# A change to a kernel

A Trainium2 kernel in Tile. Each change is traced through the code before it is run; then its result is given, and at the end why.

## The inputs

From the reference program:

~~~python
D_MODEL = 1024
BATCH = 1
SEQ = 512
DEPTH = 2
HEAD_DIM = 64
ATTN_WIDTH = D_MODEL // 2
CONV_WIDTH = D_MODEL - ATTN_WIDTH
N_ATTN_HEADS = ATTN_WIDTH // HEAD_DIM
N_CONV_GROUPS = CONV_WIDTH // HEAD_DIM
IN_PROJ_WIDTH = 3 * ATTN_WIDTH + 3 * CONV_WIDTH
CONV_K = 3
ROPE_DIM = HEAD_DIM // 4
ROPE_THETA = 500000.0
DILATED_BRANCHES = ((128, 1), (512, 4), (2048, 16))
FFN_HIDDEN = ((8 * D_MODEL // 3 + 255) // 256) * 256
RMS_EPS = 1e-6
NEG_INF = -1e30
kernel_name = "hybrid_dilated_attn_shortconv_encoder"
_drawn_inputs = setup_inputs
def setup_inputs(seed: int = 0) -> dict:
    key = jax.random.key(seed)
    ks = jax.random.split(key, 16)
    f32 = jnp.float32
    def gain(k, shape):
        return 1.0 + 0.02 * jax.random.normal(k, shape, f32)
    x = jax.random.normal(ks[0], (BATCH, SEQ, D_MODEL), f32)
    offsets = jax.random.randint(ks[1], (BATCH, 1), 0, 1024, dtype=jnp.int32)
    positions = (jnp.arange(SEQ, dtype=jnp.int32)[None, :] + offsets).astype(jnp.int32)
    return {
        "x": x,
        "positions": positions,
        "pre_mix_norm": gain(ks[2], (DEPTH, D_MODEL)),
        "w_in": jax.random.normal(ks[3], (DEPTH, D_MODEL, IN_PROJ_WIDTH), f32) * D_MODEL ** -0.5,
        "conv_w": jax.random.normal(ks[4], (DEPTH, CONV_K, CONV_WIDTH), f32) * CONV_K ** -0.5,
        "attn_out_norm": gain(ks[5], (DEPTH, ATTN_WIDTH)),
        "conv_out_norm": gain(ks[6], (DEPTH, CONV_WIDTH)),
        "w_out": jax.random.normal(ks[7], (DEPTH, D_MODEL, D_MODEL), f32) * D_MODEL ** -0.5,
        "post_mix_norm": gain(ks[8], (DEPTH, D_MODEL)),
        "pre_ffn_norm": gain(ks[9], (DEPTH, D_MODEL)),
        "w_gate_up": jax.random.normal(ks[10], (DEPTH, D_MODEL, 2 * FFN_HIDDEN), f32) * D_MODEL ** -0.5,
        "w_down": jax.random.normal(ks[11], (DEPTH, FFN_HIDDEN, D_MODEL), f32) * FFN_HIDDEN ** -0.5,
        "post_ffn_norm": gain(ks[12], (DEPTH, D_MODEL)),
    }
def setup_inputs(seed=0):
    import zlib
    import numpy as np
    out = dict(_drawn_inputs(seed))
    spreads = {}
    factors = {'attn_out_norm': 3.064, 'conv_out_norm': 3.359, 'post_ffn_norm': 3.426}
    for name, (base, spread) in spreads.items():
        noise = np.random.default_rng([zlib.crc32(name.encode()), seed]).standard_normal(out[name].shape)
        drawn = base * np.exp(spread * noise) if base else spread * noise
        out[name] = __import__('jax').numpy.asarray(drawn.astype(out[name].dtype))
    for name, factor in factors.items():
        out[name] = (out[name] * factor).astype(out[name].dtype)
    return out
~~~

## The kernel

This version passes the check below. Lines that stand in the diff are not repeated here, as marked.

~~~python
from contextlib import ExitStack
import numpy as np
import concourse.bass as bass
import concourse.tile as tile
from concourse import mybir
from concourse._compat import with_exitstack
from concourse.masks import make_identity
F32 = mybir.dt.float32
F32R = mybir.dt.float32r
I32 = mybir.dt.int32
AF = mybir.ActivationFunctionType
ALU = mybir.AluOpType
PSUM = bass.MemoryType.PSUM
P = 128
S = 512
D = 1024
DEPTH = 2
NT = S // P
KT = D // P
FFN = 2816
# ... lines 21 to 29 stand in the diff
    rest = two_pi
    for _ in range(2):
        m, e = np.frexp(rest)
        p = np.ldexp(np.floor(np.ldexp(m, 11)), int(e) - 11)
        parts.append(float(p))
        rest -= p
    parts.append(float(np.float32(rest)))
    return parts
@with_exitstack
def encoder(ctx: ExitStack, tc: tile.TileContext, x, pos, freqs, mask, cols, rows, w, out):
    nc = tc.nc
    cpool = ctx.enter_context(tc.tile_pool(name="cpool", bufs=1))
    sb = ctx.enter_context(tc.tile_pool(name="sb", bufs=1))
    ps = ctx.enter_context(tc.tile_pool(name="ps", bufs=1, space=PSUM))
    uid = [0]
    def nm(base):
        uid[0] += 1
        return f"{base}_{uid[0]}"
    def big(shape, dt=F32):
        return sb.tile(shape, dt, tag="big", bufs=12, name=nm("big"))
    def tmp(shape, dt=F32):
        return sb.tile(shape, dt, tag="tmp", bufs=4, name=nm("tmp"))
    def mid(shape, dt=F32):
# ... lines 53 to 60 stand in the diff
        nc.sync.dma_start(xt, x[t * P:(t + 1) * P, :])
        x_sb.append(xt)
    def load_row(l, i):
        g = sb.tile([P, D], F32, tag="gain", bufs=2, name=nm("gain"))
        nc.scalar.dma_start(g, rows[l, i].partition_broadcast(P))
        return g
    gain0 = load_row(0, 0)
    ident = cpool.tile([P, P], F32, tag="ident", name="ident")
    make_identity(nc, ident)
    col_sb = cpool.tile([P, DEPTH, 20], F32, tag="cols", name="col_sb")
    nc.scalar.dma_start(col_sb, cols)
    pos_sb = cpool.tile([P, NT], I32, tag="pos", name="pos_sb")
    nc.scalar.dma_start(pos_sb, pos)
    frq_sb = cpool.tile([P, 8], F32, tag="frq", name="frq_sb")
    nc.scalar.dma_start(frq_sb, freqs.partition_broadcast(P))
    mask_sb = cpool.tile([P, 896], F32, tag="mask", name="mask_sb")
# ... lines 77 to 96 stand in the diff
        nc.tensor.matmul(o, sl, mh, start=False, stop=stop)
    def rsqrt_mean(s0, s1, n, k):
        v = small(k)
        if s1 is None:
            nc.vector.tensor_scalar(v, s0, n * EPS, None, op0=ALU.add)
        else:
            nc.vector.tensor_scalar(v, s0, s1, n * EPS, op0=ALU.add, op1=ALU.add)
        yi = small(k, I32)
        nc.vector.tensor_scalar(yi, v.bitcast(I32), 1, None, op0=ALU.logical_shift_right)
        y = small(k)
        nc.vector.tensor_scalar(y.bitcast(I32), yi, -1.0, float(0x5F3759DF), op0=ALU.mult, op1=ALU.add)
        for it in range(3):
            f = float(n) ** 0.5 if it == 2 else 1.0
            t = small(k)
            if k == 1:
                nc.vector.scalar_tensor_tensor(t, y, v, y, op0=ALU.mult, op1=ALU.mult)
            else:
                nc.vector.tensor_mul(t, y, y)
                nc.vector.tensor_mul(t, t, v)
            nc.vector.tensor_scalar(t, t, -0.5 * f, 1.5 * f, op0=ALU.mult, op1=ALU.add)
            y2 = small(k)
            nc.vector.tensor_mul(y2, y, t)
# ... lines 119 to 133 stand in the diff
            hi = hT[0][g][:, :, t * P:(t + 1) * P]
# ... lines 135 to 155 stand in the diff
        for t in range(NT):
            nc.vector.tensor_scalar(ang[:, t, :], frq_sb, posf[:, t:t + 1], None, op0=ALU.mult)
        a = ang.rearrange("p t f -> p (t f)")
        k = small(32)
        kc = small(32)
        nc.vector.tensor_scalar(k, a, float(1.0 / (2 * np.pi)), MAGIC, op0=ALU.mult, op1=ALU.add)
        nc.vector.tensor_scalar(k, k, -MAGIC, None, op0=ALU.add)
        nc.vector.tensor_scalar(kc, k, 1.0 / 2048.0, MAGIC, op0=ALU.mult, op1=ALU.add)
        nc.vector.tensor_scalar(kc, kc, -MAGIC, 2048.0, op0=ALU.add, op1=ALU.mult)
        nc.vector.tensor_sub(k, k, kc)
        parts = _pi_parts()
        for c in parts:
            for kk in (kc, k):
                nc.vector.scalar_tensor_tensor(a, kk, -c, a, op0=ALU.mult, op1=ALU.add)
        nc.vector.tensor_scalar(k, a, float(1.0 / (2 * np.pi)), MAGIC, op0=ALU.mult, op1=ALU.add)
        nc.vector.tensor_scalar(k, k, -MAGIC, None, op0=ALU.add)
        for c in parts:
# ... lines 173 to 185 stand in the diff
            nc.gpsimd.memset(nat, 1.0 - which)
            src = sn if which else cs
            for hd in range(2):
                lo8 = nat[:, :, hd * 64:hd * 64 + 8]
                hi8 = nat[:, :, hd * 64 + 8:hd * 64 + 16]
                if which:
                    nc.vector.tensor_scalar(lo8, src, -1.0, None, op0=ALU.mult)
# ... lines 193 to 199 stand in the diff
            nc.scalar.copy(tab, b)
            tabs.append(tab)
        return tabs
    SWAP = [(i + 8) % 16 if i < 16 else i for i in range(32)]
    def rope_split(acc, tabs, hi, lo):
        a = tmp([P, S])
        s = tmp([P, S])
        nc.vector.tensor_mul(a, acc, tabs[0])
        nc.vector.stream_shuffle(s, acc, SWAP)
        nc.vector.tensor_mul(s, s, tabs[1])
# ... lines 210 to 249 stand in the diff
        nc.scalar.activation(hi, src, AF.Copy, scale=gcol)
        nc.vector.scalar_tensor_tensor(lo, src, gcol, hi.bitcast(F32), op0=ALU.mult, op1=ALU.subtract)
        if idx == 0:
            nc.scalar.activation(sq, src, AF.Square)
        else:
# ... lines 255 to 260 stand in the diff
        nc.vector.tensor_mul(z, c, u)
        y = tmp([P, S])
        nc.vector.tensor_scalar(y, z, tap[:, 1:2], None, op0=ALU.mult)
        nc.vector.scalar_tensor_tensor(y[:, 1:], z[:, :S - 1], tap[:, 0:1], y[:, 1:], op0=ALU.mult, op1=ALU.add)
# ... lines 265 to 314 stand in the diff
                    held["u", i] = t
                else:
# ... lines 317 to 371 stand in the diff
            return acth[m // 2][:, m % 2, 0, :], acth[m // 2][:, m % 2, 1, :]
        def split(m, src):
# ... lines 374 to 383 stand in the diff
                nc.vector.tensor_mul(sg, accs[1], sg)
                split(m, sg)
            else:
# ... lines 387 to 444 stand in the diff
    for l in range(DEPTH):
        wi = w_in[l].reshape(KT, P, 3072)
# ... lines 447 to 456 stand in the diff
            order += [1536 + i * P, 2560 + i * P, 2048 + i * P]
        for k in range(6):
            chunks.append(two(order[2 * k], order[2 * k + 1]))
        wo = w_out[l].reshape(2, 4, P, 2, 512)
        for f in range(2):
            for c in range(2):
                chunks.append(wo[c, :, :, f, :].transpose(1, 0, 2).reshape(P, 2048))
        wg = w_gate_up[l].reshape(KT, P, 2, MT, P)
        for m in range(MT):
            chunks.append(wg[:, :, :, m, :].transpose(1, 0, 2, 3).reshape(P, 2048))
        wd = w_down[l].reshape(MT, P, 2, 512).transpose(2, 0, 1, 3).reshape(2 * MT, P, 512)
        for c in range(11):
            chunks.append(wd[4 * c:4 * c + 4].transpose(1, 0, 2).reshape(P, 2048))
        for c in chunks:
            out[n] = c
            n += 1
    return out
def _columns(attn_out_norm, conv_out_norm, conv_w):
    out = np.empty((P, DEPTH, 20), np.float32)
    for l in range(DEPTH):
        out[:, l, C_ATT:C_ATT + 4] = attn_out_norm[l].reshape(4, P).T
        out[:, l, C_CNV:C_CNV + 4] = conv_out_norm[l].reshape(4, P).T
        out[:, l, C_TAP:C_TAP + 12] = conv_w[l].reshape(3, 4, P).transpose(2, 1, 0).reshape(P, 12)
    return out
def _mask_table():
    d = np.arange(896)[None, :] - 384 - np.arange(P)[:, None]
    a = np.abs(d)
    c = (a <= 64).astype(int) + ((a <= 256) & (d % 4 == 0)) + (d % 16 == 0)
    t = np.full(d.shape, -1e30)
    t[c > 0] = 8.0 * np.log(c[c > 0])
    return t.astype(np.float32)
def kernel(**inputs):
    import concourse.bacc as _bacc
    from concourse.bass_utils import run_bass_kernel_spmd as _run
    a = {k: np.ascontiguousarray(np.asarray(v)) for k, v in inputs.items()}
    arrays = {
        "in_x": a["x"].reshape(S, D),
        "in_pos": np.ascontiguousarray(a["positions"].reshape(NT, P).T),
        "in_freqs": np.power(np.float32(500000.0), -np.arange(0, 16, 2, dtype=np.float32) / np.float32(16)),
        "in_mask": _mask_table(),
        "in_cols": _columns(a["attn_out_norm"], a["conv_out_norm"], a["conv_w"]),
        "in_rows": np.stack([a["pre_mix_norm"], a["post_mix_norm"], a["pre_ffn_norm"], a["post_ffn_norm"]], axis=1),
        "in_w": _weight_chunks(a["w_in"], a["w_out"], a["w_gate_up"], a["w_down"]),
    }
    nc = _bacc.Bacc("TRN2", target_bir_lowering=False, num_devices=1)
    args = [nc.dram_tensor(k, v.shape, mybir.dt.from_np(v.dtype), kind="ExternalInput").ap() for k, v in arrays.items()]
    args.append(nc.dram_tensor("out_0_dram", (S, D), F32, kind="ExternalOutput").ap())
    with tile.TileContext(nc) as tc:
        encoder(tc, *args)
    r = _run(nc, [arrays], core_ids=[0])
    return r.results[0]["out_0_dram"].reshape(1, S, D)
~~~

## The check

Each version is built for the chip and then run in the instruction-level simulator with its race detector on. The run must end, and the outputs must be finite and agree with the reference within bounds. A version can fail by a data race, a semaphore race, a deadlock, NaN or inf, wrong values, a read of memory that it has not written, or a refusal by the build. The simulator fills memory that was never written with NaN and refuses most reads of bytes that still belong to an earlier tile. Tile gives a tile its slot at its first write; tiles of one tag take their slots in the order in which the code first writes them, while other ready work may be reordered; a deadlock over slots is found when the kernel is built.

## Change 1, to the kernel above

~~~diff
--- before.py
+++ after.py
@@ -21,9 +21,11 @@
 MT = FFN // P
 NCHUNK = 49
 EPS = 1e-6
-NCOL = 36
 MAGIC = 12582912.0
 C_ATT, C_CNV, C_TAP = 0, 4, 8
+RAW_AHEAD, LOOK, WBUFS = 1, 3, 4
+NDIRECT = 6
+PACE = (1,)
 def _pi_parts():
     two_pi = 2.0 * np.pi
     parts = []
@@ -53,8 +55,8 @@
         return sb.tile(shape, dt, tag="mid", bufs=3, name=nm("mid"))
     def small(n, dt=F32):
         return sb.tile([P, n], dt, tag="small", bufs=24, name=nm("small"))
-    def bank(tag="acc", shape=(P, 512)):
-        return ps.tile(list(shape), F32, tag=tag, bufs=5 if tag == "acc" else 3, name=nm(tag))
+    def bank(tag):
+        return ps.tile([P, 512], F32, tag=tag, bufs={"acc": 4, "att": 3, "pv": 1}[tag], name=nm(tag))
     x_sb = []
     for t in range(NT):
         xt = cpool.tile([P, D], F32, tag=f"x{t}", name=f"x{t}")
@@ -77,20 +79,27 @@
     nc.scalar.dma_start(mask_sb, mask)
     ones = cpool.tile([P, 2], F32, tag="ones", name="ones")
     nc.gpsimd.memset(ones, 1.0)
-    class Halves:
-        pass
-    def load_chunk(l, c):
-        raw = sb.tile([P, 2048], F32, tag="raw", bufs=2, name=nm("raw"))
-        nc.sync.dma_start(raw, w[l * NCHUNK + c])
-        res = []
-        for h in range(2):
-            hi = sb.tile([P, 1024], F32R, tag="wh", bufs=4, name=nm("wh"))
-            lo = sb.tile([P, 1024], F32R, tag="wl", bufs=4, name=nm("wl"))
-            src = raw[:, h * 1024:(h + 1) * 1024]
-            nc.scalar.copy(hi, src)
-            nc.vector.tensor_sub(lo, src, hi.bitcast(F32))
-            res.append((hi, lo))
-        return res
+    raws = {}
+    halves = {}
+    def split_half(i):
+        if i >= 2 * DEPTH * NCHUNK or i in halves:
+            return
+        n = i // 2
+        for c in range(n, min(n + RAW_AHEAD, DEPTH * NCHUNK - 1) + 1):
+            if c not in raws:
+                raws[c] = sb.tile([P, 2048], F32, tag="raw", bufs=RAW_AHEAD + 1, name=nm("raw"))
+                nc.sync.dma_start(raws[c], w[c])
+        src = raws[n][:, (i % 2) * 1024:(i % 2) * 1024 + 1024]
+        hi = sb.tile([P, 1024], F32R, tag="wh", bufs=WBUFS, name=nm("wh"))
+        lo = sb.tile([P, 1024], F32R, tag="wl", bufs=WBUFS, name=nm("wl"))
+        nc.scalar.copy(hi, src)
+        nc.vector.tensor_sub(lo, src, hi.bitcast(F32))
+        halves[i] = (hi, lo)
+    def take(n, h):
+        i = 2 * n + h
+        for k in range(i, i + LOOK + 1):
+            split_half(k)
+        return halves[i]
     def mm3(o, sh, sl, mh, ml, start, stop):
         nc.tensor.matmul(o, sh, mh, start=start, stop=False)
         nc.tensor.matmul(o, sh, ml, start=False, stop=False)
@@ -119,15 +128,17 @@
             y = y2
         return y
     def new_hT():
-        return ([big([P, 4, S], F32R) for _ in range(2)], [big([P, 4, S], F32R) for _ in range(2)])
-    def norm_tile(t, gain, hT):
+        return [[big([P, 4, S], F32R) for _ in range(2)] for _ in range(2)]
+    def normed(t, gain):
         h = mid([P, D])
         ss = small(1)
         nc.scalar.activation(h, x_sb[t], AF.Square, accum_out=ss)
         r = rsqrt_mean(ss, None, D, 1)
         nc.vector.scalar_tensor_tensor(h, x_sb[t], r, gain, op0=ALU.mult, op1=ALU.mult)
+        return h
+    def transposed(t, h, hT, tag):
         for g in range(2):
-            b = bank("aux")
+            b = bank(tag)
             for k in range(4):
                 nc.tensor.transpose(b[:, k * P:(k + 1) * P], h[:, (4 * g + k) * P:(4 * g + k + 1) * P], ident)
             b4 = b.rearrange("p (k t) -> p k t", k=4)
@@ -135,21 +146,20 @@
             lo = hT[1][g][:, :, t * P:(t + 1) * P]
             nc.scalar.copy(hi, b4)
             nc.vector.tensor_sub(lo, b4, hi.bitcast(F32))
-    def stat_w(halves, kt, kper, width, off):
-        hi, lo = halves[kt // kper]
-        b = (kt % kper) * width + off
-        return hi[:, b:b + P], lo[:, b:b + P]
-    def proj_pair(halves, hT, cuts=((0, S),)):
-        accs = [bank(), bank()]
-        for (c0, c1) in cuts:
-            for kt in range(KT):
-                for m in range(2):
-                    sh, sl = stat_w(halves, kt, 4, 256, m * P)
-                    mh = hT[0][kt // 4][:, kt % 4, c0:c1]
-                    ml = hT[1][kt // 4][:, kt % 4, c0:c1]
-                    mm3(accs[m][:, c0:c1], sh, sl, mh, ml, kt == 0, kt == KT - 1)
+    def pair_part(n, accs, hT, c0, c1, step=None):
+        for kt in range(KT):
+            hi, lo = take(n, kt // 4)
+            for m in range(2):
+                b = (kt % 4) * 256 + m * P
+                mm3(accs[m][:, c0:c1], hi[:, b:b + P], lo[:, b:b + P], hT[0][kt // 4][:, kt % 4, c0:c1],
+                    hT[1][kt // 4][:, kt % 4, c0:c1], kt == 0, kt == KT - 1)
+            if step is not None:
+                step()
+    def pair_full(n, hT, step=None):
+        accs = [bank("acc"), bank("acc")]
+        pair_part(n, accs, hT, 0, S, step)
         return accs
-    def rotary_tables():
+    def rotary_values():
         posf = small(NT)
         nc.vector.tensor_copy(posf, pos_sb)
         ang = cpool.tile([P, NT, 8], F32, tag="ang", name="ang")
@@ -173,13 +183,14 @@
             nc.vector.scalar_tensor_tensor(a, k, -c, a, op0=ALU.mult, op1=ALU.add)
         lim = 3.1415925
         nc.vector.tensor_scalar(a, a, lim, -lim, op0=ALU.min, op1=ALU.max)
-        r = ang
         sn = cpool.tile([P, NT, 8], F32, tag="sn", name="sn")
         cs = cpool.tile([P, NT, 8], F32, tag="cs", name="cs")
-        nc.scalar.activation(sn, r, AF.Sin)
+        nc.scalar.activation(sn, ang, AF.Sin)
         nc.vector.scalar_tensor_tensor(a, a, -1.0, a, op0=ALU.mult, op1=ALU.max)
         nc.vector.tensor_scalar(a, a, -1.0, float(np.pi / 2), op0=ALU.mult, op1=ALU.add)
-        nc.scalar.activation(cs, r, AF.Sin)
+        nc.scalar.activation(cs, ang, AF.Sin)
+        return cs, sn
+    def rotary_tables(cs, sn):
         tabs = []
         for which in range(2):
             nat = mid([P, NT, P])
@@ -193,7 +204,7 @@
                 else:
                     nc.vector.tensor_copy(lo8, src)
                 nc.vector.tensor_copy(hi8, src)
-            b = bank("aux")
+            b = bank("att")
             for t in range(NT):
                 nc.tensor.transpose(b[:, t * P:(t + 1) * P], nat[:, t, :], ident)
             tab = cpool.tile([P, S], F32, tag=f"rot{which}", name=f"rot{which}")
@@ -210,40 +221,6 @@
         nc.vector.tensor_add(a, a, s)
         nc.scalar.copy(hi, a)
         nc.vector.tensor_sub(lo, a, hi.bitcast(F32))
-    def attention(pair, qk, V, merged, l, sq):
-        o = bank()
-        for half in range(2):
-            PT = [mid([P, NT, 2 * P]) for _ in range(2)]
-            for qi in range(2):
-                qt = 2 * half + qi
-                q0 = qt * P
-                for hd in range(2):
-                    r = slice(hd * 64, hd * 64 + 64)
-                    sc = bank("aux")
-                    mm3(sc, qk[r, 0, q0:q0 + P], qk[r, 1, q0:q0 + P], qk[r, 2, :], qk[r, 3, :], True, True)
-                    sm = tmp([P, S])
-                    mx = small(1)
-                    off = 384 - P * qt
-                    nc.vector.tensor_tensor_reduce(sm, sc, mask_sb[:, off:off + S], 1.0, -3e38,
-                                                   op0=ALU.add, op1=ALU.max, accum_out=mx)
-                    nm_ = small(1)
-                    nc.vector.tensor_scalar(nm_, mx, -0.125, None, op0=ALU.mult)
-                    den = small(1)
-                    nc.scalar.activation(sm, sm, AF.Exp, bias=nm_, scale=0.125, accum_out=den)
-                    rden = small(1)
-                    nc.vector.reciprocal(rden, den)
-                    nc.vector.tensor_scalar(sm, sm, rden, None, op0=ALU.mult)
-                    tp = bank("aux")
-                    for k in range(NT):
-                        nc.tensor.transpose(tp[:, k * P:(k + 1) * P], sm[:, k * P:(k + 1) * P], ident)
-                    dst = PT[hd][:, :, qi * P:(qi + 1) * P]
-                    nc.scalar.copy(dst, tp.rearrange("p (k q) -> p k q", k=NT))
-            for k in range(NT):
-                for hd in range(2):
-                    hc = (2 * pair + hd) * 64
-                    nc.tensor.matmul(o[hd * 64:hd * 64 + 64, half * 256:half * 256 + 256],
-                                     V[:, k, hc:hc + 64], PT[hd][:, k, :], start=k == 0, stop=k == NT - 1)
-        finish_merged(o, pair, col_sb[:, l, C_ATT + pair:C_ATT + pair + 1], merged, pair, sq)
     def finish_merged(src, idx, gcol, merged, kt, sq):
         hi = merged[kt // 2][:, kt % 2, 0, :]
         lo = merged[kt // 2][:, kt % 2, 1, :]
@@ -255,6 +232,70 @@
             t = tmp([P, S])
             nc.scalar.activation(t, src, AF.Square)
             nc.gpsimd.tensor_add(sq, sq, t)
+    def attention(l, qks, V, merged, sq):
+        state = {"tail": None}
+        def scores(pair, qt, hd):
+            r = slice(hd * 64, hd * 64 + 64)
+            qk = qks[pair]
+            q0 = qt * P
+            sc = bank("att")
+            mm3(sc, qk[r, 0, q0:q0 + P], qk[r, 1, q0:q0 + P], qk[r, 2, :], qk[r, 3, :], True, True)
+            sm = tmp([P, S])
+            mx = small(1)
+            off = 384 - P * qt
+            nc.vector.tensor_tensor_reduce(sm, sc, mask_sb[:, off:off + S], 1.0, -3e38,
+                                           op0=ALU.add, op1=ALU.max, accum_out=mx)
+            neg = small(1)
+            nc.vector.tensor_scalar(neg, mx, -0.125, None, op0=ALU.mult)
+            den = small(1)
+            nc.scalar.activation(sm, sm, AF.Exp, bias=neg, scale=0.125, accum_out=den)
+            rden = small(1)
+            nc.vector.reciprocal(rden, den)
+            nc.vector.tensor_scalar(sm, sm, rden, None, op0=ALU.mult)
+            return sm
+        def turned(sm, dst):
+            tp = bank("att")
+            for k in range(NT):
+                nc.tensor.transpose(tp[:, k * P:(k + 1) * P], sm[:, k * P:(k + 1) * P], ident)
+            nc.scalar.copy(dst, tp.rearrange("p (k q) -> p k q", k=NT))
+        def weighted(pair, half, PT, o):
+            for k in range(NT):
+                for hd in range(2):
+                    hc = (2 * pair + hd) * 64
+                    nc.tensor.matmul(o[hd * 64:hd * 64 + 64, half * 256:half * 256 + 256],
+                                     V[:, k, hc:hc + 64], PT[hd][:, k, :], start=k == 0, stop=k == NT - 1)
+            if half == 1:
+                finish_merged(o, pair, col_sb[:, l, C_ATT + pair:C_ATT + pair + 1], merged, pair, sq)
+        waiting = []
+        o = None
+        for pair in range(4):
+            for half in range(2):
+                PT = None
+                for qi in range(2):
+                    for hd in range(2):
+                        sm = scores(pair, 2 * half + qi, hd)
+                        yield
+                        if len(waiting) >= 1:
+                            waiting.pop(0)()
+                            yield
+                        if PT is None:
+                            PT = [mid([P, NT, 2 * P]) for _ in range(2)]
+                            if half == 0:
+                                o = bank("pv")
+                        def stage(sm=sm, dst=PT[hd][:, :, qi * P:(qi + 1) * P], last=qi == 1 and hd == 1,
+                                  a=(pair, half, PT, o)):
+                            turned(sm, dst)
+                            if last:
+                                state["tail"] = a
+                        waiting.append(stage)
+                        if state["tail"] is not None and not (qi == 0 and hd == 0):
+                            weighted(*state["tail"])
+                            state["tail"] = None
+                            yield
+        while waiting:
+            waiting.pop(0)()
+            yield
+        weighted(*state["tail"])
     def conv_tile(i, u, b, c, merged, l, sq):
         tap = col_sb[:, l, C_TAP + 3 * i:C_TAP + 3 * i + 3]
         z = tmp([P, S])
@@ -265,50 +306,61 @@
         nc.vector.scalar_tensor_tensor(y[:, :S - 1], z[:, 1:], tap[:, 2:3], y[:, :S - 1], op0=ALU.mult, op1=ALU.add)
         nc.vector.tensor_mul(y, y, b)
         finish_merged(y, i, col_sb[:, l, C_CNV + i:C_CNV + i + 1], merged, 4 + i, sq)
-    def row_scales(sq):
-        b = bank("aux")
+    def row_scales(sq, tag):
+        b = bank(tag)
         for t in range(NT):
             nc.tensor.matmul(b[:, 2 * t:2 * t + 2], sq[:, t * P:(t + 1) * P], ones, start=True, stop=True)
         s = small(8)
         nc.vector.tensor_copy(s, b[:, 0:8])
         return rsqrt_mean(s, None, 512, 8)
-    def layer(l, hT, gain_next):
-        tabs = tables
-        first = l == 0
-        qks = [None] * 4
-        def qk_chunk(j, cuts=((0, S),)):
-            accs = proj_pair(load_chunk(l, chunk_qk[j]), hT, cuts)
-            qk = big([P, 4, S], F32R)
-            rope_split(accs[0], tabs, qk[:, 0, :], qk[:, 1, :])
-            rope_split(accs[1], tabs, qk[:, 2, :], qk[:, 3, :])
-            qks[j] = qk
-        chunk_qk = [0, 3, 4, 5]
-        merged = None
-        qk_chunk(0)
-        vacc = [bank() for _ in range(NT)]
-        for c in range(2):
-            halves = load_chunk(l, 1 + c)
-            for k in range(4):
-                kt = 4 * c + k
-                mh, ml = (z[:, (k % 2) * 512:(k % 2) * 512 + 512] for z in halves[k // 2])
-                for t in range(NT):
-                    sh = hT[0][c][:, k, t * P:(t + 1) * P]
-                    sl = hT[1][c][:, k, t * P:(t + 1) * P]
-                    mm3(vacc[t], sh, sl, mh, ml, kt == 0, kt == KT - 1)
+    def in_proj_attention(l, hT, h, tables):
+        base = l * NCHUNK
         V = big([P, NT, S])
         for t in range(NT):
-            nc.scalar.copy(V[:, t, :], vacc[t])
-        merged = [big([P, 2, 2, S], F32R) for _ in range(4)]
+            for i in (t, t + 1):
+                if i < NT and h[i] is not None and (i == t or h[0] is None):
+                    transposed(i, h[i], hT, "acc")
+                    h[i] = None
+            acc = bank("acc")
+            for kt in range(KT):
+                hi, lo = take(base + kt // 4, (kt % 4) // 2)
+                c = (kt % 2) * 512
+                mm3(acc, hT[0][kt // 4][:, kt % 4, t * P:(t + 1) * P], hT[1][kt // 4][:, kt % 4, t * P:(t + 1) * P],
+                    hi[:, c:c + 512], lo[:, c:c + 512], kt == 0, kt == KT - 1)
+            nc.scalar.copy(V[:, t, :], acc)
+        if tables is None:
+            tables = rotary_tables(*rotary_values())
+        qks = [None] * 4
+        merged = [None] * 4
         sq_a = sb.tile([P, S], F32, tag="sqa", bufs=1, name=nm("sqa"))
         sq_c = sb.tile([P, S], F32, tag="sqc", bufs=1, name=nm("sqc"))
-        usb = [None] * 4
-        order = [("u", 0), ("c", 0), ("b", 0), ("u", 1), ("c", 1), ("b", 1),
-                 ("u", 2), ("c", 2), ("b", 2), ("u", 3), ("c", 3), ("b", 3)]
+        att = attention(l, qks, V, merged, sq_a)
+        count = [0]
+        def advance():
+            for _ in range(PACE[count[0] % len(PACE)]):
+                next(att, None)
+            count[0] += 1
+        for j in range(4):
+            if j == 1:
+                merged[0:2] = [big([P, 2, 2, S], F32R) for _ in range(2)]
+            seen = [0]
+            def step():
+                seen[0] += 1
+                if j > 1 or (j == 1 and seen[0] > 4):
+                    advance()
+            accs = pair_full(base + 2 + j, hT, step)
+            qk = big([P, 4, S], F32R)
+            rope_split(accs[0], tables, qk[:, 0, :], qk[:, 1, :])
+            rope_split(accs[1], tables, qk[:, 2, :], qk[:, 3, :])
+            qks[j] = qk
+        merged[2:4] = [big([P, 2, 2, S], F32R) for _ in range(2)]
+        kinds = ["u", "c", "b"] * 4
         held = {}
-        def conv_chunk(n):
-            accs = proj_pair(load_chunk(l, 6 + n), hT)
+        for n in range(6):
+            accs = pair_full(base + 6 + n, hT, advance)
             for m in range(2):
-                kind, i = order[2 * n + m]
+                i, kind = divmod(2 * n + m, 3)
+                kind = "ucb"[kind]
                 if kind == "u":
                     t = sb.tile([P, S], F32, tag="u", bufs=2, name=nm("u"))
                     nc.scalar.copy(t, accs[m])
@@ -317,55 +369,58 @@
                     held[kind, i] = accs[m]
                 if kind == "b":
                     conv_tile(i, held["u", i], held["b", i], held["c", i], merged, l, sq_c)
-        attention(0, qks[0], V, merged, l, sq_a)
-        for j in range(1, 4):
-            qk_chunk(j)
-            attention(j, qks[j], V, merged, l, sq_a)
-        for n in range(6):
-            conv_chunk(n)
+        for _ in att:
+            pass
+        return merged, sq_a, sq_c, tables
+    def out_proj(l, merged, sq_a, sq_c):
+        base = l * NCHUNK + 12
         gpost = load_row(l, 1)
         gffn = load_row(l, 2)
-        rs_a = row_scales(sq_a)
-        rs_c = row_scales(sq_c)
         mix = [big([P, 2, D]) for _ in range(2)]
         ssq = [small(2) for _ in range(NT)]
-        hT2 = None
-        for f in range(2):
-            ha = load_chunk(l, 12 + 2 * f)
-            hc = load_chunk(l, 13 + 2 * f)
-            if f == 1:
-                hT2 = new_hT()
-            accs = [[None, None] for _ in range(NT)]
-            def part(t, which):
-                acc = bank()
-                for k in range(4):
-                    kt = 4 * which + k
-                    mh, ml = (z[:, (k % 2) * 512:(k % 2) * 512 + 512] for z in (ha, hc)[which][k // 2])
-                    st = merged[kt // 2]
-                    sh = st[:, kt % 2, 0, t * P:(t + 1) * P]
-                    sl = st[:, kt % 2, 1, t * P:(t + 1) * P]
-                    mm3(acc, sh, sl, mh, ml, k == 0, k == 3)
-                return acc
-            for t in range(NT):
-                m = mix[t // 2][:, t % 2, f * 512:f * 512 + 512]
-                a = part(t, 0)
-                nc.scalar.activation(m, a, AF.Copy, scale=rs_a[:, 2 * t:2 * t + 1])
-                c = part(t, 1)
-                nc.vector.scalar_tensor_tensor(m, c, rs_c[:, 2 * t:2 * t + 1], m, op0=ALU.mult, op1=ALU.add)
-                j = tmp([P, S])
-                nc.scalar.activation(j, m, AF.Square, accum_out=ssq[t][:, f:f + 1])
-                nc.gpsimd.tensor_mul(m, m, gpost[:, f * 512:f * 512 + 512])
-                if f == 1:
-                    r = rsqrt_mean(ssq[t][:, 0:1], ssq[t][:, 1:2], D, 1)
-                    nc.vector.scalar_tensor_tensor(x_sb[t], mix[t // 2][:, t % 2, :], r, x_sb[t],
-                                                   op0=ALU.mult, op1=ALU.add)
-                    norm_tile(t, gffn, hT2)
+        hT = None
+        hs = [None] * NT
+        def part(t, f, which, tag):
+            acc = bank(tag)
+            for k in range(4):
+                kt = 4 * which + k
+                hi, lo = take(base + 2 * f + which, k // 2)
+                c = (k % 2) * 512
+                st = merged[kt // 2]
+                mm3(acc, st[:, kt % 2, 0, t * P:(t + 1) * P], st[:, kt % 2, 1, t * P:(t + 1) * P],
+                    hi[:, c:c + 512], lo[:, c:c + 512], k == 0, k == 3)
+            return acc
+        a = [part(0, 0, 0, "acc"), part(1, 0, 0, "acc")]
+        rs_a = row_scales(sq_a, "att")
+        a += [part(t, 0, 0, "acc") for t in (2, 3)]
+        rs_c = row_scales(sq_c, "att")
+        def evac(t, f, a, c):
+            m = mix[t // 2][:, t % 2, f * 512:f * 512 + 512]
+            nc.scalar.activation(m, a, AF.Copy, scale=rs_a[:, 2 * t:2 * t + 1])
+            nc.vector.scalar_tensor_tensor(m, c, rs_c[:, 2 * t:2 * t + 1], m, op0=ALU.mult, op1=ALU.add)
+            j = tmp([P, S])
+            nc.scalar.activation(j, m, AF.Square, accum_out=ssq[t][:, f:f + 1])
+            nc.gpsimd.tensor_mul(m, m, gpost[:, f * 512:f * 512 + 512])
+        for t in range(NT):
+            evac(t, 0, a[t], part(t, 0, 1, "att"))
+        hT = new_hT()
+        for t in range(NT):
+            a = part(t, 1, 0, "att")
+            c = part(t, 1, 1, "att")
+            if t >= 2:
+                transposed(t - 2, hs[t - 2], hT, "acc")
+            evac(t, 1, a, c)
+            r = rsqrt_mean(ssq[t][:, 0:1], ssq[t][:, 1:2], D, 1)
+            nc.vector.scalar_tensor_tensor(x_sb[t], mix[t // 2][:, t % 2, :], r, x_sb[t],
+                                           op0=ALU.mult, op1=ALU.add)
+            hs[t] = normed(t, gffn)
+        return hT, hs
+    def feed_forward(l, hT, hs):
+        base = l * NCHUNK + 16
         gpost = load_row(l, 3)
         gnext = load_row(l + 1, 0) if l + 1 < DEPTH else None
-        NDIRECT = 6
-        act = []
         acth = [None] * (MT // 2)
-        raw = [None] * 6
+        stage = {}
         def act_dst(m):
             if acth[m // 2] is None:
                 acth[m // 2] = big([P, 2, 2, S], F32R)
@@ -374,10 +429,7 @@
             hi, lo = act_dst(m)
             nc.scalar.copy(hi, src)
             nc.vector.tensor_sub(lo, src, hi.bitcast(F32))
-        stage = {}
-        for m in range(MT):
-            cuts = ((0, S),)
-            accs = proj_pair(load_chunk(l, 16 + m), hT2, cuts)
+        def gated(m, accs):
             sg = tmp([P, S])
             nc.scalar.activation(sg, accs[0], AF.Silu)
             if m < NDIRECT:
@@ -387,58 +439,83 @@
                 q, i = divmod(m - NDIRECT, 4)
                 if i == 0:
                     stage[q] = big([P, 4, S])
-                a = stage[q][:, i, :]
-                nc.vector.tensor_mul(a, accs[1], sg)
-        for m in range(NDIRECT, MT):
-            q, i = divmod(m - NDIRECT, 4)
-            split(m, stage[q][:, i, :])
+                nc.vector.tensor_mul(stage[q][:, i, :], accs[1], sg)
+        g0 = [bank("acc"), bank("acc")]
+        pair_part(base, g0, hT, 0, 256)
+        transposed(2, hs[2], hT, "att")
+        pair_part(base, g0, hT, 256, 384)
+        g1 = [bank("acc"), bank("acc")]
+        pair_part(base + 1, g1, hT, 0, 256)
+        transposed(3, hs[3], hT, "att")
+        pair_part(base, g0, hT, 384, 512)
+        gated(0, g0)
+        pair_part(base + 1, g1, hT, 256, 512)
+        gated(1, g1)
+        for m in range(2, MT):
+            gated(m, pair_full(base + m, hT))
+        dbase = l * NCHUNK + 38
         fx = [None, None]
         ssq = [small(2) for _ in range(NT)]
-        wd = {}
-        def wdown(u):
-            c = u // 4
-            if c not in wd:
-                wd[c] = load_chunk(l, 38 + c)
-            k = u % 4
-            return (z[:, (k % 2) * 512:(k % 2) * 512 + 512] for z in wd[c][k // 2])
-        hT3 = None
+        hT = None
+        hs = [None] * NT
+        done = set()
+        def down(f, m, t, acc):
+            if m >= NDIRECT and m not in done:
+                q, i = divmod(m - NDIRECT, 4)
+                split(m, stage[q][:, i, :])
+            done.add(m)
+            u = f * MT + m
+            wh, wl = take(dbase + u // 4, (u % 4) // 2)
+            c = (u % 2) * 512
+            hi, lo = act_dst(m)
+            mm3(acc, hi[:, t * P:(t + 1) * P], lo[:, t * P:(t + 1) * P], wh[:, c:c + 512], wl[:, c:c + 512],
+                m == 0, m == MT - 1)
+        def evac(f, t, acc):
+            j = tmp([P, S])
+            nc.scalar.activation(j, acc, AF.Square, accum_out=ssq[t][:, f:f + 1])
+            nc.vector.tensor_mul(fx[f][:, t, :], acc, gpost[:, f * 512:f * 512 + 512])
         for f in range(2):
-            accs = [bank() for _ in range(NT)]
+            accs = [bank("acc") for _ in range(NT)] if f == 0 else [bank(g) for g in ("att", "att", "att", "pv")]
             fx[f] = big([P, NT, 512])
-            def step(m, t, mh, ml):
-                hi, lo = act_dst(m)
-                mm3(accs[t], hi[:, t * P:(t + 1) * P], lo[:, t * P:(t + 1) * P], mh, ml, m == 0, m == MT - 1)
-            nk = MT if f == 0 else MT - 8
-            for m in range(nk):
-                mh, ml = wdown(f * MT + m)
+            tail = 4 if f == 0 else 8
+            for m in range(MT - tail):
+                if f == 0:
+                    for k in range(m, min(m + 4, MT)):
+                        if k >= NDIRECT and k not in done:
+                            q, i = divmod(k - NDIRECT, 4)
+                            split(k, stage[q][:, i, :])
+                            done.add(k)
                 for t in range(NT):
-                    step(m, t, mh, ml)
+                    down(f, m, t, accs[t])
             if f == 1 and gnext is not None:
-                hT3 = new_hT()
+                hT = new_hT()
             for t in range(NT):
-                for m in range(nk, MT):
-                    mh, ml = wdown(f * MT + m)
-                    step(m, t, mh, ml)
-                y = fx[f][:, t, :]
-                j = tmp([P, S])
-                nc.scalar.activation(j, accs[t], AF.Square, accum_out=ssq[t][:, f:f + 1])
-                nc.vector.tensor_mul(y, accs[t], gpost[:, f * 512:f * 512 + 512])
+                for m in range(MT - tail, MT):
+                    down(f, m, t, accs[t])
+                if f == 1 and gnext is not None and t >= 2:
+                    transposed(t - 2, hs[t - 2], hT, "acc")
+                    hs[t - 2] = None
+                evac(f, t, accs[t])
                 if f == 1:
                     r = rsqrt_mean(ssq[t][:, 0:1], ssq[t][:, 1:2], D, 1)
                     for g in range(2):
                         xs = x_sb[t][:, g * 512:g * 512 + 512]
                         nc.vector.scalar_tensor_tensor(xs, fx[g][:, t, :], r, xs, op0=ALU.mult, op1=ALU.add)
                     if gnext is not None:
-                        norm_tile(t, gnext, hT3)
+                        hs[t] = normed(t, gnext)
                     else:
                         nc.scalar.dma_start(out[t * P:(t + 1) * P, :], x_sb[t])
-        return hT3
-    hT = new_hT()
-    for t in range(NT):
-        norm_tile(t, gain0, hT)
-    tables = rotary_tables()
-    for l in range(DEPTH):
-        hT = layer(l, hT, None)
+        return hT, hs
+    with tc.manual_schedule():
+        for i in range(LOOK):
+            split_half(i)
+        hs = [normed(t, gain0) for t in range(NT)]
+        hT = new_hT()
+        tables = None
+        for l in range(DEPTH):
+            merged, sq_a, sq_c, tables = in_proj_attention(l, hT, hs, tables)
+            hT, hs = out_proj(l, merged, sq_a, sq_c)
+            hT, hs = feed_forward(l, hT, hs)
 def _weight_chunks(w_in, w_out, w_gate_up, w_down):
     out = np.empty((DEPTH * NCHUNK, P, 2048), np.float32)
     n = 0
@@ -447,10 +524,10 @@
         def two(a, b):
             c = np.stack([wi[:, :, a:a + P], wi[:, :, b:b + P]], axis=2)
             return c.transpose(1, 0, 2, 3).reshape(P, 2048)
-        chunks = [two(0, 512)]
+        chunks = []
         for c in range(2):
             chunks.append(wi[4 * c:4 * c + 4, :, 1024:1536].transpose(1, 0, 2).reshape(P, 2048))
-        for j in range(1, 4):
+        for j in range(4):
             chunks.append(two(j * P, 512 + j * P))
         order = []
         for i in range(4):
~~~

### Trace

1. Hunks in order.
 - Constants: `RAW_AHEAD, LOOK, WBUFS = 1, 3, 4`, `NDIRECT`, `PACE`.
 - `bank`: tags acc 4, att 3, pv 1.
 - `split_half`/`take` replace `load_chunk`; tags raw (2), wh (4), wl (4).
 - `normed` and `transposed` replace `norm_tile`; tags mid, big.
 - `pair_part`/`pair_full` replace `proj_pair`; rotary is split in two, with a bank of att.
 - `attention` becomes a generator over mid, tmp, att, pv.
 - `in_proj_attention`: V computed token tile by token tile, then qk and conv with attention interleaved.
 - `out_proj`, `feed_forward`: new bank tags, delayed transposes, `down`.
 - Driver: everything under `with tc.manual_schedule():`.
 - Host: V chunks come first, qk chunks at 2..5.

2. PSUM space. Each tile is [P, 512] F32, 2048 bytes, one bank. 4 + 3 + 1 = 8 banks, which fills the 16 KiB per partition. This fits.

3. Chunk numbering. `chunks = []`, then two V chunks (0, 1), four qk chunks (2..5), six conv (6..11), four out (12..15), 22 gate/up (16..37), 11 down (38..48). The code uses `base + 2 + j`, `base + 6 + n`, `l * NCHUNK + 12`, `+ 16`, `+ 38`. All agree, and the total is 49. `w[c]` uses the global index, last 97; `c` is bounded by `DEPTH * NCHUNK - 1`. The halves are bounded by `2 * DEPTH * NCHUNK`.

4. Raw slots. `split_half(2n)` creates raw n+1, which takes the slot of raw n-1. Its last reader is the split of half 2n-1, earlier in the code. That closes.

5. Mid tiles in attention: can a half need four of three slots? A half's PT pair is A, B. In the next half, (0,0) pops the last stage of the old half and sets `state["tail"]`. At (0,1) the pop writes the new PT[0], the third slot; then `weighted(*state["tail"])` reads A and B for the last time. The new PT[1] is first written at (1,0). Three slots suffice.

6. Mid tiles in the driver. `hs = [normed(t, gain0) for t in range(NT)]` needs four tiles of three slots. The ScalarE Square of tile 3 waits for the readers of h[0], the PE transposes in `transposed(0)`. Those need h[0], `ident` and two free acc banks, nothing later on ScalarE. With a wait on each engine's own queue this resolves. A global one-at-a-time order would already block here; the per-engine reading is the lenient one and is used below.

7. Weight halves, first trips in V of layer 0. Prologue: `split_half(0..2)`. Token tile t = 0:
 - `for i in (t, t + 1)`: transposes of tiles 0 and 1 are written.
 - kt 0, 1: `take(0, 0)`, i = 0, `for k in range(i, i + LOOK + 1)` splits half 3. Halves 0..3 fill the four wh slots.
 - kt 2, 3: `take(0, 1)`, i = 1, splits half 4: the fifth wh tile, which needs the slot of half 0.
 - kt 4..5: half 5 (slot of 1). kt 6..7: half 6 (slot of 2).
 The halves dictionary keeps half 0, and t = 1, 2, 3 call `take(base, 0)` again and read it. So who still reads half 0 when half 4 is to be written? The matmuls of t = 1, 2 and 3. A tile is released only after all its accessors, so half 4 waits for the t = 3 matmul on half 0.

8. Does PE reach t = 3 without anything behind that wait? The ScalarE sequence as written is: `nc.scalar.copy(hi, src)` for half 4, then those of 5 and 6, then `nc.scalar.copy(V[:, 0, :], acc)`, then at t = 1 `transposed(2, ...)` with its `nc.scalar.copy(hi, b4)`, then at t = 2 the copy for tile 3. The t = 3 matmuls have as stationary operand `hT[0][...][:, kt % 4, t * P:(t + 1) * P]`, which is written by the tile 3 copy. The Trainium skill's PSUM page says that the ScalarE queue is strict FIFO, so the tile 3 copy cannot pass a blocked half 4 copy on that queue. The cycle:
 - half 4 copy on ScalarE waits for the t = 3 matmul on half 0;
 - that matmul waits for the hT copy of tile 3;
 - that copy stands behind the half 4 copy on ScalarE.
 The cycle needs only that ScalarE work keeps the order of the code.

9. Could the order be changed? Free scheduling could issue the hT copies before the half 4 copy, since they are of other tags and other ready work may be reordered. But the whole body is inside `with tc.manual_schedule():`, whose name says that the written order is taken. Its body is not printed, so this point carries the remaining uncertainty. The old code had no such wait: `load_chunk` was called after the last matmul on the evicted halves had been written.

10. Same question in `feed_forward`. `pair_part(base, g0, hT, 0, 256)` takes half 1 of the chunk at kt = 4 and splits local half 4 over local half 0. Local half 0 is read again by `pair_part(base, g0, hT, 384, 512)`, whose moving operand comes from the ScalarE copies of `transposed(3, ...)`, written after the half 4 copy. The cycle repeats.

11. Down tail of layer 0, f = 1: units 36..43 are local halves 18..21. At t = 0, taking 19 splits 22 over 18; half 18 is read again at t = 3. PE before that has `transposed(0, ...)` at t = 2, which needs `normed(0)` and its ScalarE Square behind the half 22 copy. Again a cycle. For f = 0 the tail (local halves 9, 10) has no PE work between that needs ScalarE, so it drains.

12. Remaining places. Conv banks: n = 0 holds c0, n = 1 adds b0 and u1, and u1 is copied out; four acc banks suffice. Big slots: V, four qks and four hT make 9; merged bring 13 in all, but the last merged tile is first written at conv i = 2, after hT readers of earlier work and pair 0's qk are mostly past: about 52 advances have run by n = 4, against some 17 per pair, so qks[0] is free. `qks[1]` is set before the roughly 17th advance, since j = 1 gives only four. No wrong operand shows here.

13. Weighing. Numbers, banks and chunk indices agree. The lookahead of three halves over four slots leaves room only for the current half, while V, the first gate/up chunk and the down tail return to older halves. The first meeting is half 4 against half 0 in layer 0. Under the written order it is a circular wait on every run, found when the build assigns slots. Only a scheduler that still moves the hT copies ahead would avoid it. The forecast is a slot deadlock.

Verdict before the run: it deadlocks (chance of passing: 17 in 100).

### Result

The version deadlocked.

~~~text
DeadlockException: Deadlock detected!
Tile wh_68_255 (needed by I-257, InstTensorCopy from kernel.py::95) is waiting for a slot of tag 'wh' of pool 'sb' (bufs=4); all of that tag's slots are held by wh_4_95, wh_65_243, wh_6_99, wh_9_105.
Tile raw_72_275 (needed by I-276, InstDMACopy from kernel.py::91) is waiting for a slot of tag 'raw' of pool 'sb' (bufs=2); all of that tag's slots are held by raw_67_253, raw_8_103.
Tile acc_78_328 (needed by I-329, InstMatmult from kernel.py::143) is waiting for a slot of tag 'acc' of pool 'ps' (bufs=4); all of that tag's slots are held by acc_64_242, acc_75_288, acc_76_295, acc_77_302.
If the tiles on a line above must be live at the same time, raise bufs= for their tag or give some of them another tag.
  line 581, in kernel: with tile.TileContext(nc) as tc:
~~~

## Trying a fix

Steps 7 and 8 found it: half 4, `wh_68_255`, waits while `wh_4_95`, `wh_6_99`, `wh_9_105` and `wh_65_243`, halves 0 to 3, await later V reads. `take` must not look past halves still to be re-read; every repeated pass, step 10's and 11's included, needs that cap.

~~~diff
--- before.py
+++ after.py
@@ -96,7 +96,8 @@
         nc.vector.tensor_sub(lo, src, hi.bitcast(F32))
         halves[i] = (hi, lo)
-    def take(n, h):
+    def take(n, h, keep=None):
         i = 2 * n + h
-        for k in range(i, i + LOOK + 1):
+        top = i + LOOK if keep is None else min(i + LOOK, keep + WBUFS - 1)
+        for k in range(i, top + 1):
             split_half(k)
         return halves[i]
@@ -147,7 +148,7 @@
             nc.scalar.copy(hi, b4)
             nc.vector.tensor_sub(lo, b4, hi.bitcast(F32))
-    def pair_part(n, accs, hT, c0, c1, step=None):
+    def pair_part(n, accs, hT, c0, c1, step=None, keep=None):
         for kt in range(KT):
-            hi, lo = take(n, kt // 4)
+            hi, lo = take(n, kt // 4, keep)
             for m in range(2):
                 b = (kt % 4) * 256 + m * P
@@ -324,5 +325,5 @@
             acc = bank("acc")
             for kt in range(KT):
-                hi, lo = take(base + kt // 4, (kt % 4) // 2)
+                hi, lo = take(base + kt // 4, (kt % 4) // 2, 2 * base if t < NT - 1 else None)
                 c = (kt % 2) * 512
                 mm3(acc, hT[0][kt // 4][:, kt % 4, t * P:(t + 1) * P], hT[1][kt // 4][:, kt % 4, t * P:(t + 1) * P],
@@ -385,5 +386,6 @@
             for k in range(4):
                 kt = 4 * which + k
-                hi, lo = take(base + 2 * f + which, k // 2)
+                keep = 2 * (base + (which if f == 0 else 2)) if t < NT - 1 else None
+                hi, lo = take(base + 2 * f + which, k // 2, keep)
                 c = (k % 2) * 512
                 st = merged[kt // 2]
@@ -442,9 +444,9 @@
                 nc.vector.tensor_mul(stage[q][:, i, :], accs[1], sg)
         g0 = [bank("acc"), bank("acc")]
-        pair_part(base, g0, hT, 0, 256)
+        pair_part(base, g0, hT, 0, 256, keep=2 * base)
         transposed(2, hs[2], hT, "att")
-        pair_part(base, g0, hT, 256, 384)
+        pair_part(base, g0, hT, 256, 384, keep=2 * base)
         g1 = [bank("acc"), bank("acc")]
-        pair_part(base + 1, g1, hT, 0, 256)
+        pair_part(base + 1, g1, hT, 0, 256, keep=2 * base)
         transposed(3, hs[3], hT, "att")
         pair_part(base, g0, hT, 384, 512)
@@ -460,5 +462,5 @@
         hs = [None] * NT
         done = set()
-        def down(f, m, t, acc):
+        def down(f, m, t, acc, keep=None):
             if m >= NDIRECT and m not in done:
                 q, i = divmod(m - NDIRECT, 4)
@@ -466,5 +468,5 @@
             done.add(m)
             u = f * MT + m
-            wh, wl = take(dbase + u // 4, (u % 4) // 2)
+            wh, wl = take(dbase + u // 4, (u % 4) // 2, keep)
             c = (u % 2) * 512
             hi, lo = act_dst(m)
@@ -491,6 +493,7 @@
                 hT = new_hT()
             for t in range(NT):
+                keep = 2 * dbase + (f * MT + MT - tail) // 2 if t < NT - 1 else None
                 for m in range(MT - tail, MT):
-                    down(f, m, t, accs[t])
+                    down(f, m, t, accs[t], keep)
                 if f == 1 and gnext is not None and t >= 2:
                     transposed(t - 2, hs[t - 2], hT, "acc")
~~~

With `keep`, each new half takes a slot whose last reader is already written, in V, `part`, the split gate passes and both down tails. No re-read group exceeds four halves, and no space is added. The `raw` order is unchanged. The counts of `big` reach 12 of 12 around `fx[0]`, and `mid` reaches 3 of 3 in attention. A fault in a left-out line or a value error hidden by the deadlock remains the risk. Chance of passing: 84 in 100.

The patched version passed the check.

The run confirms that the cap on `take` lets the build order every instruction and keeps the values in bounds; the patched version was not run on a chip. It cures the fault, giving up part of the lookahead in repeated passes. "every repeated pass" is too wide: `part(t, 0, 0, "acc")` rereads half 0, but its later reads need no ScalarE work behind the new split. No hunk was tested alone.

## Why change 1 failed

The deciding rule is that a slot is released only after its tile's last reader, and the message shows it at work; under `with tc.manual_schedule():` ScalarE keeps the order of the code, so nothing written behind the blocked copy goes ahead of it. Before the change, V ran token tiles inside the loop over `k` on four `vacc` banks, so each half was read in one pass and `load_chunk` came after the evicted halves' last matmul.

On a chip. The build stops while the instructions are being ordered, so no program exists and nothing reaches a chip.

The trace in hindsight. The forecast was right. Steps 7 and 8 decided it. Step 8 closed the cycle through tile 3's hT copy; the message shows PE stopping one link earlier, at tile 3's transpose, likely for want of an `acc` bank that V's t = 0 result holds until a copy behind the blocked one on ScalarE.

Step 11 is false about f = 0. The loop before the tail ends at m = 17 and splits activations only up to 20, so `split(21, ...)` comes in the tail at t = 0, m = 21. It stands on ScalarE behind the copy of half 13, which m = 20 splits over half 9. Half 9 is read again up to t = 3, after the m = 21 matmul of t = 0, so that place has the cycle too.

Step 13's list of places that return to older halves leaves out `out_proj`: half 6 goes over half 2 at f = 0, with `part(3, 0, 1, "att")` needing the bank of the first `part(t, 0, 1, "att")`. The patched version limits it with `keep`, and likewise the places of steps 10 and 11; those cycles were not run.

Step 9 guessed at `tc.manual_schedule()`, whose body is not printed; the result settles that no reordering avoided the cycle.

To carry over. When weight tiles are split ahead through a rotating tag inside a loop that rereads earlier tiles, check whether the furthest tile split exceeds the oldest tile still to be read plus the slot count minus one. Where it does and all of that tag's slots are held by tiles still to be read, the split must wait, and where the engines keep the order of the code, as under `with tc.manual_schedule():`, the wait is a deadlock if the last reader of each of them, or work ahead of it on its own engine, needs work that stands behind the blocked split, bank evacuations included.
